# A change to a kernel

A Trainium2 kernel in raw Bass. Each change is traced through the code before it is run; then its result is given, and at the end why.

## The inputs

From the reference program:

~~~python
D_MODEL = 1024
BATCH = 1
SEQ = 512
DEPTH = 1
MIX_WIDTH = D_MODEL
ATT_WIDTH = MIX_WIDTH // 2
ATT_HEAD_DIM = 64
ATT_HEADS = ATT_WIDTH // ATT_HEAD_DIM
ROT_DIM = ATT_HEAD_DIM // 4
ROPE_THETA = 500000.0
MOBA_BLOCK = 256
MOBA_TOPK = 3
Q_CHUNK = 128
MLSTM_WIDTH = MIX_WIDTH - ATT_WIDTH
MLSTM_HEADS = 4
MLSTM_HEAD_DIM = MLSTM_WIDTH // MLSTM_HEADS
MLSTM_CHUNK = 64
CONV_WIDTH = 4
NORM_EPS = 1e-6
IN_SPLITS = (ATT_WIDTH,) * 4 + (MLSTM_WIDTH,) * 5 + (MLSTM_HEADS,) * 2
kernel_name = 'hybrid_moba_mlstm_block'
_drawn_inputs = setup_inputs
def setup_inputs(seed: int = 0) -> dict:
    key = jax.random.key(seed)
    ks = jax.random.split(key, 12)
    f32 = jnp.float32
    nrm = lambda k, shape: jax.random.normal(k, shape, f32)
    in_cols = sum(IN_SPLITS)
    return {
        'x': nrm(ks[0], (BATCH, SEQ, D_MODEL)),
        'pre_norm_g': 1.0 + 0.05 * nrm(ks[1], (DEPTH, D_MODEL)),
        'w_in': nrm(ks[2], (DEPTH, D_MODEL, in_cols)) * D_MODEL ** -0.5,
        'mlstm_i_bias': 0.1 * nrm(ks[3], (DEPTH, MLSTM_HEADS)),
        'mlstm_f_bias': jnp.linspace(3.0, 6.0, MLSTM_HEADS, dtype=f32)[None, :] + 0.01 * nrm(ks[4], (DEPTH, MLSTM_HEADS)),
        'conv_w': nrm(ks[5], (DEPTH, CONV_WIDTH, 2 * MLSTM_WIDTH)) * CONV_WIDTH ** -0.5,
        'conv_b': 0.01 * nrm(ks[6], (DEPTH, 2 * MLSTM_WIDTH)),
        'attn_out_g': 1.0 + 0.05 * nrm(ks[7], (DEPTH, ATT_WIDTH)),
        'mlstm_out_g': 1.0 + 0.05 * nrm(ks[8], (DEPTH, MLSTM_WIDTH)),
        'w_out': nrm(ks[9], (DEPTH, MIX_WIDTH, D_MODEL)) * MIX_WIDTH ** -0.5,
        'post_norm_g': 1.0 + 0.05 * nrm(ks[10], (DEPTH, D_MODEL)),
    }
def setup_inputs(seed=0):
    import zlib
    import numpy as np
    out = dict(_drawn_inputs(seed))
    spreads = {}
    factors = {'mlstm_i_bias': 200.0, 'conv_b': 8.0, 'mlstm_out_g': 12.237, 'attn_out_g': 3.435}
    for name, (base, spread) in spreads.items():
        noise = np.random.default_rng([zlib.crc32(name.encode()), seed]).standard_normal(out[name].shape)
        drawn = base * np.exp(spread * noise) if base else spread * noise
        out[name] = jnp.asarray(drawn.astype(out[name].dtype))
    for name, factor in factors.items():
        out[name] = (out[name] * factor).astype(out[name].dtype)
    return out
~~~

## The kernel

This version passes the check below. Parts that the changes do not touch are left out, as marked.

~~~python
from contextlib import ExitStack
import numpy as np
import concourse.bass as bass
from concourse import mybir
F32 = mybir.dt.float32
F32R = mybir.dt.float32r
ALU = mybir.AluOpType
ACT = mybir.ActivationFunctionType
P = 128
SEQ = 512
D = 1024
NT = SEQ // P
NK = D // P
AW = 512
AH, DH = 8, 64
MH, MD = 4, 128
MV = MD + 2
# ... lines 18 to 26 left out
SLOTS = [("in", "cols", k, MVC) for k in range(NK)]
for _h, _c in enumerate((AZ, AK, AV, AQ)):
    for _m in (MQ, MK):
        SLOTS += [("in", "heads", k, _m + _h * MD) for k in (0, 4)]
    SLOTS += [("in", "cols", k, _c) for k in range(NK)]
for _c in (MZ, MO):
    SLOTS += [("in", "cols", k, _c) for k in range(NK)]
for _r in (4, 0):
    SLOTS += [("out", "cols", _r + k, c * AW) for c in range(2) for k in range(4)]
S_MV, S_AZ, S_AK, S_AV, S_AQ, S_MZ, S_MO, S_OM, S_OA = 0, 12, 24, 36, 48, 56, 64, 72, 80
# ... lines 37 to 42 left out
X_CHUNKS = ((0, 1), (1, 1), (2, 2), (4, 2), (6, 2))
X_OF = [c for c, (_k, _n) in enumerate(X_CHUNKS) for _ in range(_n)]
X_BEFORE = {0: 0, 1: 1, 2: 2, 3: 3, 4: 4}
FIRST_ON_POOL = S_MO
def on_pool(n):
    return n >= FIRST_ON_POOL
R_PRE, R_AG, R_MG, R_CB, R_CW, R_END = 0, 8, 12, 16, 24, 56
F_X = 0
F_E, F_PM, F_ACC, F_U, F_END = 0, 1280, 2304, 4096, 5128
F_SM, F_P, F_YA, F_Y = 0, 1024, 2048, 3072
R_MV, R_QK, R_P, R_KT, R_V, R_SIZE = 0, 4160, 6208, 8768, 12864, 16960
R_PT, R_QT = 0, 4608
P_AT = [0, 512, 896, 1152]
NU = NT * AH
UNITS = [("mv", t) for t in range(NT)]
for _h, _g in enumerate(("az", "ak", "av", "aq")):
    UNITS += [("qk", 2 * _h), ("qk", 2 * _h + 1)] + [(_g, t) for t in range(NT)]
UNITS += [(_g, t) for _g in ("mz", "mo") for t in range(NT)] + [("om", n) for n in range(2 * NT)]
UNIT_SLOT = {("mv", 3): 8, ("az", 3): S_AZ + 8, ("ak", 3): S_AK + 8, ("av", 3): S_AV + 8, ("aq", 3): S_AQ + 8,
             ("mz", 3): S_MZ + 8, ("mo", 3): S_MO + 8, ("om", 3): S_OM + 4, ("om", 7): S_OM + 8}
UNIT_SLOT.update({("qk", n): S_Q[n // 2] + 2 * (n % 2) + 2 for n in range(2 * MH)})
# ... lines 64 to 84 stand in the diff
    for _k in range(NK):
        _at = PART_AT[NK * _n + _k]
        _event(_at, "z_part", _n, _k)
        if _n == NT - 1:
            _event(_at + 1, "cut", S_OM + _k)
    _event(_at + 1, "z", _n)
for _n in range(2 * NT):
    for _k in range(4):
        _at = PART_AT[NT * NK + 4 * _n + _k]
        _event(_at, "om", _n, _k)
# ... lines 95 to 102 stand in the diff
OA_ORDER = ((0, 0, 27), (1, 0, 28), (0, 1, 30), (1, 1, 33), (2, 0, 35), (2, 1, 36), (3, 0, 37), (3, 1, 38))
OA_OF = {(_i, _c): _n for _n, (_i, _c, _at) in enumerate(OA_ORDER)}
# ... lines 105 to 123 stand in the diff
def _sharers():
# ... lines 125 to 143 stand in the diff
    return NT - 1 - u // AH, u % AH
def build(nc, x, pre_g, w_in, i_bias, f_bias, conv_w, conv_b, attn_g, mlstm_g, w_out, post_g, rope, out):
    with ExitStack() as ctx:
        def sb(name, shape, dt=F32):
            return ctx.enter_context(nc.sbuf_tensor(name, shape, dt))
        def sem(name):
            return ctx.enter_context(nc.semaphore(name))
        xT_hi = sb("xT_hi", [P, NK, SEQ], F32R)
        xT_lo = sb("xT_lo", [P, NK, SEQ], F32R)
        w_raw = sb("w_raw", [P, RAW, AW])
        w_hi = sb("w_hi", [P, RING, AW], F32R)
        w_lo = sb("w_lo", [P, RING, AW], F32R)
        farena = sb("farena", [P, F_END])
        rarena = sb("rarena", [P, R_SIZE], F32R)
        silu_az = sb("silu_az", [P, NT, AW])
        gy = sb("gy", [P, 2, NT, AW])
        stage = sb("stage", [P, NT, AW])
        rbc = sb("rbc", [P, SEQ])
        gains = sb("gains", [P, AW])
        ident = sb("ident", [P, P])
        ones = sb("ones", [P, P])
# ... lines 165 to 171 left out
        wg_raw = sb("wg_raw", [P, NK, 8])
        wg_hi = sb("wg_hi", [P, NK, 32], F32R)
        wg_lo = sb("wg_lo", [P, NK, 32], F32R)
# ... lines 175 to 193 left out
        mx = sb("mx", [P, NU])
        rsum = sb("rsum", [P, NU])
        rrec = sb("rrec", [P, NU])
# ... lines 197 to 202 left out
        bank = [ctx.enter_context(nc.psum_tensor(f"bank{i}", [P, 512], F32)) for i in range(8)]
        def f_part(at, *shape):
            n = int(np.prod(shape))
            v = farena[:, at:at + n]
            return v if len(shape) == 1 else v.rearrange("p (a b) -> p a b", a=shape[0]) if len(shape) == 2 \
                else v.rearrange("p (a b c) -> p a b c", a=shape[0], b=shape[1])
        def r_part(at, *shape):
            n = int(np.prod(shape))
            v = rarena[:, at:at + n]
# ... lines 212 to 224 left out
        gate, ym = gy[:, 0], gy[:, 1]
# ... lines 226 to 233 left out
        ya = f_part(F_YA, 2, AW)
# ... lines 235 to 307 left out
        z_done = sem("z_done")
        mz_done = sem("mz_done")
        mz_gated = sem("mz_gated")
# ... lines 311 to 318 left out
        turn_lo = sem("turn_lo")
# ... lines 320 to 333 left out
        masked = sem("masked")
# ... lines 335 to 337 left out
        pt_lo = sem("pt_lo")
# ... lines 339 to 345 left out
        om_done = sem("om_done")
        oa_ps = sem("oa_ps")
        y_done = sem("y_done")
# ... lines 349 to 357 left out
        def projected(eng, *p):
            if p in UNIT_SLOT:
                eng.wait_ge(w_used, UNIT_SLOT[p])
            else:
                eng.wait_ge(proj_ps, sum(1 for q in UNITS[:UNITS.index(p) + 1] if q not in UNIT_SLOT))
        def low_done(eng, n):
            eng.wait_ge(w_lo_done[n % 2], n // 2 + 1)
        def shared(kind, n):
            return bank[SHARED[kind, n][0]]
        def turn_tile(n):
            _, kind, i = TURNS[n]
            return (0, i) if kind == "ym" else (4, NT - 1 - i)
# ... lines 370 to 376 left out
        def _(sp):
# ... lines 378 to 382 left out
            for n, (mat, kind, k, c) in enumerate(SLOTS):
# ... lines 384 to 388 left out
                if kind == "cols":
                    src = w[0, k * P:(k + 1) * P, c:c + AW]
                    dst = w_raw[:, n % RAW, :]
                else:
                    src = w[0, k * P:(k + 4) * P, c:c + MD].rearrange("(k p) c -> p k c", p=P)
                    dst = w_raw[:, n % RAW, :].rearrange("p (k c) -> p k c", k=4)
                sp.dma_start(dst, src).then_inc(raw_in[n % RAW], 16)
                if n == NK - 1:
# ... lines 397 to 402 left out
                if n == S_AV + 4:
# ... lines 404 to 410 left out
            sp.wait_ge(turn_ps, TURN_OF["ya", 1] + 1)
# ... lines 412 to 425 left out
        def _(g):
            def rows_of(p):
                return p.rearrange("o (c p) -> (o c) p", p=P)
            g.memset(ident[:], 0.0).then_inc(cleared, 1)
            g.wait_ge(cleared, 1)
            g.affine_select(out=ident[:], in_=ident[:], compare_op=ALU.not_equal, fill=1.0, base=0,
# ... lines 432 to 454 left out
            def rsqrt(dst, src):
                return g.tensor_tensor(dst, src, mhalf[:, 0:src.shape[1]], ALU.pow)
# ... lines 457 to 476 left out
            def cut(n):
# ... lines 478 to 495 left out
            for b in range(S_MZ + 2, LAST_SLOT + 1):
                cut(b + AHEAD)
                if b == S_MZ + 2:
                    head_rsqrt(2 * MH - 2)
                if b == S_MZ + 4:
                    head_rsqrt(2 * MH - 1)
            def ym_gain(t):
                g.wait_ge(ym_done, 2 * MH)
                g.wait_ge(gain_in, 32)
                g.tensor_tensor(ym[:, t, :], ym[:, t, :], gains[:], ALU.mult).then_inc(ym_gained, 1)
            def ym_gate(t):
                g.wait_ge(mz_gated, t + 1)
                g.wait_ge(ym_gained, t + 1)
                g.tensor_tensor(gate[:, t, :], gate[:, t, :], ym[:, t, :], ALU.mult).then_inc(gate_done, 1)
            def ya_norm(i):
                t = NT - 1 - i
                yv = ya[:, i % 2, :].rearrange("p (h d) -> p h d", h=AH)
                g.wait_ge(rrec_done, i + 1)
                g.wait_ge(ya_summed, 2 * i + 2)
                g.tensor_tensor(yv, yv, rrec[:, AH * i:AH * i + AH].unsqueeze(2).to_broadcast([P, AH, DH]),
                                ALU.mult).then_inc(ya_done, 1)
                g.wait_ge(ya_done, i + 1)
                g.wait_ge(az_gained, t + 1)
                g.tensor_tensor(silu_az[:, t, :], ya[:, i % 2, :], silu_az[:, t, :], ALU.mult).then_inc(ya_gated, 1)
            def y_gain(i, c):
                n = OA_OF[i, c]
                g.wait_ge(post_in, 16)
                g.wait_ge(ssy_done, n + 1)
                g.tensor_tensor(yb[:, i % 2, c * AW:(c + 1) * AW], yb[:, i % 2, c * AW:(c + 1) * AW],
                                post[:, c * AW:(c + 1) * AW], ALU.mult).then_inc(y_gained, 1)
            for s in range(STEPS):
                for kind, what in EVENTS.get(s, ()):
# ... lines 528 to 534 stand in the diff
                        rsqrt(ra[:, i:i + 1], msa[:, i:i + 1]).then_inc(ra_done, 1)
                    elif kind == "y_sq" and i < NT - 1:
                        y_gain(*what)
                    elif kind == "y_fin":
                        g.wait_ge(msy_done, i + 1)
                        rsqrt(ry[:, i:i + 1], msy[:, i:i + 1]).then_inc(ry_done, 1)
                if s < 2:
                    ym_gain(2 * s)
                    ym_gain(2 * s + 1)
                if 3 <= s < 3 + NT:
                    ym_gate(s - 3)
        def az_evac(a, t):
            projected(a, "az", t)
            a.wait_ge(ssx_done, NT)
            a.activation(silu_az[:, t, :], bank[t][:], ACT.Silu, scale=rx[:, t:t + 1]).then_inc(az_done, 1)
        def mz_evac(a, t):
            projected(a, "mz", t)
            a.wait_ge(rx_half_done, 1)
            a.activation(gate[:, t, :], bank[t][:], ACT.Tanh, scale=rx_half[:, t:t + 1]).then_inc(mz_done, 1)
        def z_evac(a, t):
            projected(a, "mo", t)
            a.wait_ge(rx_half_done, 1)
# ... lines 557 to 559 left out
            a.activation(tmp[:, t % 2, :], shared("z", t)[:], ACT.Tanh, scale=rx_half[:, t:t + 1]).then_inc(z_done, 1)
        def om_evac(a, n):
            c, t = n // NT, n % NT
            projected(a, "om", n)
            a.wait_ge(turn_ps, TURN_OF["ym", t] + 1)
            a.wait_ge(ym_gated, t + 1)
            a.activation(y_mlstm[:, c, t, :], shared("om", n)[:], ACT.Copy).then_inc(om_done, 1)
# ... lines 567 to 571 left out
        def _(a):
            def cut(n):
# ... lines 574 to 579 left out
            def x_hi(k):
                a.wait_ge(xt_ps, k + 1)
                a.wait_ge(par_done, 1)
                a.activation(xT_hi[:, k, :], bank[4 + k % 2][:], ACT.Copy, scale=pcol[:, R_PRE + k:R_PRE + k + 1])\
# ... lines 584 to 597 left out
            cut(0)
            x_hi(1)
            cut(1)
            for k in range(2, NK):
                cut(k)
# ... lines 603 to 607 left out
            for n in range(RING, RING + 4):
                cut(n)
# ... lines 610 to 629 left out
                w = SEQ - P * j
                a.wait_ge(pm_done, n + 1)
                if h:
                    a.wait_ge(mpv_ps, 2 * h)
                a.activation(pm_hi[:, P_AT[j]:P_AT[j] + w], pm[:, n % 2, 0:w], ACT.Copy).then_inc(pm_hi_done, 1)
            def k_copy(t):
                projected(a, "ak", t)
                a.activation(keys[:, t, :], bank[t][:], ACT.Copy, scale=rx[:, t:t + 1]).then_inc(k_raw, 1)
            def v_high(t):
                projected(a, "av", t)
                a.activation(v_hl[:, t * AH:(t + 1) * AH, 0:DH], bank[t][:].rearrange("p (h d) -> p h d", h=AH),
                             ACT.Copy, scale=rx[:, t:t + 1]).then_inc(v_hi_done, 1)
            def q_copy(i):
                t = NT - 1 - i
                projected(a, "aq", i)
                a.wait_ge(kt_ps, NT)
                a.activation(queries[:, i, :], bank[i][:], ACT.Copy, scale=rx[:, t:t + 1]).then_inc(q_raw, 1)
            def q_high(i):
                a.wait_ge(qt_ps, i + 1)
                a.activation(qT[:, 2 * i, :], bank[4 + i % 2][:], ACT.Copy).then_inc(qt_hi, 1)
            def turn_high(n):
# ... lines 651 to 657 stand in the diff
                    cut(b + AHEAD - 2)
                    cut(b + AHEAD - 1)
                if b == S_MZ + 1:
                    for i in range(NT):
                        q_copy(i)
                cut(b + AHEAD)
                if b == S_QK:
                    a.wait_ge(onep_done, 1)
                    a.activation(rows[0], rows[2], ACT.Ln).then_inc(ln_done, 1)
                if b == S_QK + 7:
                    a.wait_ge(aT_done, 1)
                    a.activation(emt[:], bank[6][:, 0:NT * 32].rearrange("p (t c) -> p t c", t=NT)[:, :, 16:16 + MH],
                                 ACT.Exp).then_inc(emt_done, 1)
                for h in range(MH):
                    if b - 2 in PE_ST and PE_ST[b - 2][0] == h:
                        pm_high(*PE_ST[b - 2])
                    for c in range(2):
                        if b == S_Q[h] + 2 * c + 5:
                            conv_silu(2 * h + c)
                        if b == ST_AT[h] + c:
                            decays(h, 2 * c)
                            decays(h, 2 * c + 1)
                for c in range(2):
                    for t in (2 * c, 2 * c + 1):
                        if b == S_AK - 3 + c:
                            az_evac(a, t)
                        if b == S_AV - 3 + c:
                            k_copy(t)
                        if b == S_AQ - 3 + c:
# ... lines 687 to 694 stand in the diff
                for kind, done in (("ya", ssa_done), ("y", ssy_done)):
                    if squares[kind]:
                        a.wait_ge(done, squares[kind])
            def exp_of(s):
                n = (unit(s)[0] + 1) * P
                a.wait_ge(masked, s + 1)
                if s >= 2:
                    a.wait_ge(pt_ps, s - 1)
                a.activation(prob[:, s % 2, 0:n], sm[:, s % 2, 0:n], ACT.Exp, scale=-1.0, bias=mx[:, s:s + 1],
                             accum_out=rsum[:, s:s + 1]).then_inc(prob_done, 1)
            def pt_high(u):
                n = (unit(u)[0] + 1) * P
                a.wait_ge(pt_ps, u + 1)
                if u >= 2:
                    a.wait_ge(pv_ps, u - 1)
                a.activation(pT[:, 2 * (u % 2), 0:n], bank[4 + u % 2][:, 0:n], ACT.Copy).then_inc(pt_hi, 1)
            for s in range(STEPS):
                events = EVENTS.get(s, ())
                for kind, what in events:
                    if kind == "mz":
                        mz_evac(a, *what)
                    elif kind == "z":
                        z_evac(a, *what)
                    elif kind == "om_out":
                        om_evac(a, *what)
                    elif kind == "cut":
                        cut(*what)
                if LAG_T <= s < NU + LAG_T:
                    pt_high(s - LAG_T)
                if s < NU:
                    exp_of(s)
# ... lines 726 to 734 stand in the diff
                        junk_free()
                        squares["ya"] += 1
                        a.activation(gains[:], ya[:, i % 2, :], ACT.Square,
                                     accum_out=ssa[:, i:i + 1]).then_inc(ssa_done, 1)
                    elif kind == "y_sq":
                        i, c = what
                        a.wait_ge(y_done, OA_OF[i, c] + 1)
                        junk_free()
                        squares["y"] += 1
                        a.activation(gains[:], yb[:, i % 2, c * AW:(c + 1) * AW], ACT.Square,
                                     accum_out=ssy[:, 2 * i + c:2 * i + c + 1]).then_inc(ssy_done, 1)
        @block.vector
        def _(v):
            links = [0]
            def link(ins):
                links[0] += 1
                ins.then_inc(vchain, 1)
                v.wait_ge(vchain, links[0])
            def f32(ap):
                return ap.bitcast(F32)
            def cut(n):
# ... lines 756 to 769 left out
            def x_low(k):
                v.wait_ge(xt_hi, k + 1)
                v.scalar_tensor_tensor(out=xT_lo[:, k, :], in0=bank[4 + k % 2][:],
                                       scalar=pcol[:, R_PRE + k:R_PRE + k + 1], in1=f32(xT_hi[:, k, :]), op0=ALU.mult,
                                       op1=ALU.subtract).then_inc(xt_lo, 1)
            x_low(0)
            cut(0)
            x_low(1)
            cut(1)
            for k in range(2, NK):
                cut(k)
# ... lines 781 to 783 left out
            for q in range(2):
                raw = wg_raw[:, :, 4 * q:4 * q + 4].unsqueeze(2).to_broadcast([P, NK, NT, MH])
# ... lines 786 to 798 left out
            for t in range(NT):
                v.tensor_scalar(rbc[:, t * P:(t + 1) * P], ident[:], rx[:, t:t + 1], None,
                                ALU.mult).then_inc(diag_done, 1)
            cut(RING)
            cut(RING + 1)
# ... lines 804 to 814 left out
            cut(RING + 2)
            cut(RING + 3)
# ... lines 817 to 876 left out
            def pm_low(h, j):
# ... lines 878 to 880 left out
                part = (slice(None), slice(P_AT[j], P_AT[j] + w))
                v.tensor_tensor(pm_lo[part], pm[:, n % 2, 0:w], f32(pm_hi[part]), ALU.subtract).then_inc(pm_lo_done, 1)
# ... lines 883 to 902 left out
            def head_norm(n):
# ... lines 904 to 907 left out
                for q in range(2):
                    ins = v.tensor_scalar(ym[:, t0 + q, h * MD:(h + 1) * MD], pv[:, q, 0:MD], mva[:, q, 0:1],
                                          hsc[:, q:q + 1], ALU.subtract, ALU.mult)
                ins.then_inc(ym_done, 1)
            def rope(buf, t):
                xs = buf.rearrange("p (h d) -> p h d", h=AH)
                ra_, rb = (rtmp[:, q, :].rearrange("p (h d) -> p h d", h=AH) for q in range(2))
                def table(at, n):
                    return rope_sb[:, t, at:at + n].unsqueeze(1).to_broadcast([P, AH, n])
# ... lines 917 to 920 left out
            def kt_low(t):
                part = (slice(None), slice(None), slice(t * P, (t + 1) * P))
                v.wait_ge(kt_hi, t + 1)
                v.tensor_tensor(kT_lo[part], bank[4 + t % 2][:].rearrange("p (k c) -> p k c", k=4), f32(kT_hi[part]),
                                ALU.subtract).then_inc(kt_lo, 1)
            def v_low(t):
                part = v_hl[:, t * AH:(t + 1) * AH]
                v.wait_ge(v_hi_done, t + 1)
                v.scalar_tensor_tensor(out=part[:, :, DH:], in0=bank[t][:].rearrange("p (h d) -> p h d", h=AH),
                                       scalar=rx[:, t:t + 1], in1=f32(part[:, :, 0:DH]), op0=ALU.mult,
# ... lines 931 to 943 left out
            def q_low(i):
                v.wait_ge(qt_hi, i + 1)
                v.tensor_tensor(qT[:, 2 * i + 1, :], bank[4 + i % 2][:], f32(qT[:, 2 * i, :]),
                                ALU.subtract).then_inc(qt_lo, 1)
            for b in range(S_QK, LAST_SLOT + 1):
                if b == S_QK:
                    cut(b + AHEAD - 2)
                    cut(b + AHEAD - 1)
                if b - 2 in PE_ST:
                    weighted(*PE_ST[b - 2])
                cut(b + AHEAD)
# ... lines 955 to 963 left out
                        .then_inc(aT_done, 1)
                if b - 3 in PE_ST:
                    pm_low(*PE_ST[b - 3])
                if b - 3 in PE_PV:
                    head_norm(2 * PE_PV[b - 3][0] + PE_PV[b - 3][1])
                if b - 2 in PE_PV:
                    head_stats(2 * PE_PV[b - 2][0] + PE_PV[b - 2][1])
                for h in range(MH):
                    for c in range(2):
                        if b == S_Q[h] + 2 * c + 6:
                            qk_low(2 * h + c)
                        if b == S_Q[h] + 2 * c + 3:
                            conv_in(2 * h + c)
                            conv(2 * h + c)
                for c in range(2):
                    if b == S_AQ - 3 + c:
                        v_low(2 * c)
                        v_low(2 * c + 1)
                if S_AV - 2 <= b < S_AV - 2 + NT:
                    k_rope(b - S_AV + 2)
                if KT_AT + 2 <= b < KT_AT + 2 + NT:
# ... lines 985 to 997 stand in the diff
                v.scalar_tensor_tensor(out=gate[:, t, :], in0=gate[:, t, :], scalar=1.0, in1=bank[t][:], op0=ALU.add,
                                       op1=ALU.mult).then_inc(mz_gated, 1)
            def z_gate(t):
                v.wait_ge(z_done, t + 1)
                v.wait_ge(gate_done, t + 1)
                v.scalar_tensor_tensor(out=ym[:, t, :], in0=tmp[:, t % 2, :], scalar=1.0, in1=gate[:, t, :], op0=ALU.add,
                                       op1=ALU.mult).then_inc(ym_gated, 1)
            def ya_half(i, q):
                v.wait_ge(pv_ps, AH * i + 4 * q + 4)
                if i >= 2:
                    v.wait_ge(ssa_done, i - 1)
                    v.wait_ge(ya_gated, i - 1)
                v.tensor_reduce(ya[:, i % 2, :].rearrange("p (h d) -> p h d", h=AH)[:, 4 * q:4 * q + 4, :],
                                bank[2 + q][:].rearrange("p (h a d) -> p h d a", h=4, a=2), mybir.AxisListType.X,
                                ALU.add).then_inc(ya_summed, 1)
            def mask(s):
                n = (unit(s)[0] + 1) * P
                v.wait_ge(score_ps, s + 1)
                if s >= 2:
                    v.wait_ge(prob_done, s - 1)
                v.tensor_tensor_reduce(sm[:, s % 2, 0:n], bank[6 + s % 2][:, 0:n], causal[:, SEQ - n:], -Q_SCALE,
                                       BIG, ALU.add, ALU.min, mx[:, s:s + 1]).then_inc(masked, 1)
            def pt_low(u):
                n = (unit(u)[0] + 1) * P
                v.wait_ge(pt_hi, u + 1)
                v.tensor_tensor(pT[:, 2 * (u % 2) + 1, 0:n], bank[4 + u % 2][:, 0:n], f32(pT[:, 2 * (u % 2), 0:n]),
                                ALU.subtract).then_inc(pt_lo, 1)
            def ya_whole(i):
# ... lines 1026 to 1032 stand in the diff
                yv = ya[:, i % 2, :].rearrange("p (h d) -> p h d", h=AH)
                v.tensor_tensor(yv, yv, rrec[:, AH * i:AH * i + AH].unsqueeze(2).to_broadcast([P, AH, DH]),
                                ALU.mult).then_inc(ya_done, 1)
                v.wait_ge(ya_done, i + 1)
                v.wait_ge(az_gained, NT - i)
                v.tensor_tensor(silu_az[:, t, :], ya[:, i % 2, :], silu_az[:, t, :], ALU.mult).then_inc(ya_gated, 1)
            def ya_scale(i):
                v.wait_ge(ssa_done, i + 1)
                v.tensor_scalar(msa[:, i:i + 1], ssa[:, i:i + 1], 1.0 / AW, EPS, ALU.mult, ALU.add).then_inc(msa_done, 1)
            def y_sum(i, c):
                n, cols = OA_OF[i, c], slice(c * AW, (c + 1) * AW)
                v.wait_ge(oa_ps, n + 1)
                v.wait_ge(om_done, 2 * NT)
                v.wait_ge(ra_done, i + 1)
                if i >= 2:
                    v.wait_ge(out_ready, 2 * (i - 1))
                v.scalar_tensor_tensor(out=yb[:, i % 2, cols], in0=shared("oa", n)[:], scalar=ra[:, i:i + 1],
                                       in1=y_mlstm[:, c, NT - 1 - i, :], op0=ALU.mult, op1=ALU.add).then_inc(y_done, 1)
                if i == NT - 1:
                    v.wait_ge(y_done, n + 1)
                    v.wait_ge(post_in, 16)
                    v.wait_ge(ym_gated, NT)
                    v.tensor_tensor(yg[:, cols], yb[:, i % 2, cols], post[:, cols], ALU.mult).then_inc(y_gained, 1)
            def y_mean(i):
                v.wait_ge(ssy_done, OA_OF[i, 1] + 1)
                link(v.tensor_scalar(msy[:, i:i + 1], ssy[:, 2 * i:2 * i + 1], ssy[:, 2 * i + 1:2 * i + 2], 1.0 / D,
                                     ALU.add, ALU.mult))
                v.tensor_scalar(msy[:, i:i + 1], msy[:, i:i + 1], EPS, None, ALU.add).then_inc(msy_done, 1)
            def y_out(i):
                v.wait_ge(ry_done, i + 1)
                v.wait_ge(xr_in[i], 16)
                v.wait_ge(y_gained, OA_OF[i, 1] + 1)
                for c in range(2):
                    cols = slice(c * AW, (c + 1) * AW)
                    v.scalar_tensor_tensor(out=xr[i][:, cols], in0=(yg if i == NT - 1 else yb[:, i % 2])[:, cols],
                                           scalar=ry[:, i:i + 1], in1=xr[i][:, cols], op0=ALU.mult,
                                           op1=ALU.add).then_inc(out_ready, 1)
            for s in range(STEPS):
                events = EVENTS.get(s, ())
                if s < NU:
                    mask(s)
                for kind, what in events:
                    if kind == "mz":
                        mz_gate(*what)
                    elif kind == "z":
                        z_gate(*what)
                if LAG_T <= s < NU + LAG_T:
                    pt_low(s - LAG_T)
# ... lines 1081 to 1088 stand in the diff
                    elif kind == "ya":
                        ya_whole(*what)
                    elif kind == "ya_ms":
                        ya_scale(*what)
                    elif kind == "y":
                        y_sum(*what)
                    elif kind == "y_fin":
                        y_mean(*what)
                    elif kind == "y_end":
                        y_out(*what)
        @block.tensor
        def _(pe):
            def product(o, hi, lo, m_hi, m_lo, start, stop):
                pe.matmul(o, hi, m_hi, start=start, stop=False)
                pe.matmul(o, hi, m_lo, start=False, stop=False)
                return pe.matmul(o, lo, m_hi, start=False, stop=stop)
            def x_part(k, t):
                cols = slice(t * P, (t + 1) * P)
                return xT_hi[:, k, cols], xT_lo[:, k, cols]
            def w_part(n, cols=slice(0, AW)):
                return w_hi[:, n % RING, cols], w_lo[:, n % RING, cols]
            pe.wait_ge(ident_done, 1)
            pe.wait_ge(par_in, 16)
            pe.transpose(bank[6][:, 0:R_AG], prow[:], ident[0:R_AG, 0:R_AG]).then_inc(par_ps, 1)
            def turn_x(k):
# ... lines 1114 to 1116 left out
                for t in range(NT):
                    mm = pe.transpose(bank[4 + k % 2][:, t * P:(t + 1) * P], x_sb[:, t, k * P:(k + 1) * P], ident[:])
                mm.then_inc(xt_ps, 1)
            def by_slot(n, k, nk, part, free):
                low_done(pe, n)
                for t in range(NT):
                    if k == 0:
                        free(t)
                    mm = product(bank[t][:], *part(k, t), *w_part(n), k == 0, k == nk - 1)
                    if k == nk - 1 and t < NT - 1:
                        mm.then_inc(proj_ps, 1)
                mm.then_inc(w_used, 1)
            def mv_slot(k):
                pe.wait_ge(xt_lo, k + 1)
                by_slot(k, k, NK, x_part, lambda t: None)
            def gate_rows_of():
                pe.wait_ge(wg_done, 2)
                pe.wait_ge(xt_lo, NK)
                for k in range(NK):
                    mm = product(bank[7][0:32, :], wg_hi[:, k, :], wg_lo[:, k, :], xT_hi[:, k, :], xT_lo[:, k, :],
                                 k == 0, k == NK - 1)
                mm.then_inc(gate_ps, 1)
            def parameter_cols():
                pe.wait_ge(par2_in, 64)
                pe.wait_ge(par_done, 1)
                pe.transpose(bank[6][:, 0:R_END - R_AG], prow2[:], ident[0:R_END - R_AG, 0:R_END - R_AG])\
                    .then_inc(par2_ps, 1)
            def bias_cols():
                pe.wait_ge(par_done, 2)
                pe.wait_ge(bias32_done, 2)
                for q in range(2):
                    mm = pe.transpose(bank[6][0:16, q * P:(q + 1) * P], bias32[:, 16 * q:16 * q + 16], ident[:])
                mm.then_inc(bias_ps, 1)
            def rx_rows():
                pe.wait_ge(consts, 1)
                pe.wait_ge(xt_lo, NK)
                for t in range(NT):
                    pe.wait_ge(diag_done, t + 1)
                    mm = pe.matmul(bank[5][:, t * P:(t + 1) * P], ones[:], rbc[:, t * P:(t + 1) * P], start=True,
                                   stop=True)
                mm.then_inc(rbc_ps, 1)
            def gate_cols():
                pe.wait_ge(grows_done, 1)
                for t in range(NT):
                    pe.transpose(bank[6][:, 32 * t:32 * t + 16], rows[5][:, t * P:(t + 1) * P], ident[0:16, 0:16])
                    mm = pe.transpose(bank[6][:, 32 * t + 16:32 * t + 32], rows[0][:, t * P:(t + 1) * P],
                                      ident[0:16, 0:16])
                mm.then_inc(gcol_ps, 1)
            def head_scores(h, j):
# ... lines 1166 to 1173 left out
                src = slice(j * P, (j + 1) * P)
                product(bank[6][:, 0:SEQ - j * P], qk_hi[:, 1, src], qk_lo[:, 1, src],
                        qk_hi[:, 0, j * P:], qk_lo[:, 0, j * P:], True, True).then_inc(st_ps, 1)
            def head_values(h, half):
# ... lines 1178 to 1182 left out
                for q in range(2):
                    t = 2 * half + q
                    for j in range(t + 1):
                        w = slice(P_AT[j] + (t - j) * P, P_AT[j] + (t - j + 1) * P)
                        mm = product(bank[7 - half][:, MV * q:MV * (q + 1)], pm_hi[:, w], pm_lo[:, w],
                                     mv_hi[:, j, h, :], mv_lo[:, j, h, :], j == 0, j == t)
                mm.then_inc(mpv_ps, 1)
# ... lines 1190 to 1197 left out
            for k in range(2, NK):
# ... lines 1199 to 1204 left out
            mv_slot(NK - 1)
            pe.wait_ge(gate_sb, 1)
            pe.matmul(bank[7][0:16, :], ident[0:32, 16:32], gate_rows, start=True, stop=True).then_inc(fgate_ps, 1)
            def qk_slot(b, n, first):
                low_done(pe, b)
                if first:
                    if n == 0:
                        pe.wait_ge(xt_lo, NK)
                    elif n == 1:
# ... lines 1214 to 1218 left out
                for kk in range(4):
                    k = 4 * (not first) + kk
                    mm = product(bank[4 + n % 2][:], *w_part(b, slice(kk * P, (kk + 1) * P)), xT_hi[:, k, :],
                                 xT_lo[:, k, :], k == 0, k == NK - 1)
                mm.then_inc(w_used, 1)
            def turn_k(t):
# ... lines 1225 to 1229 left out
                for k in range(4):
                    mm = pe.transpose(bank[4 + t % 2][:, k * P:(k + 1) * P], keys[:, t, k * P:(k + 1) * P], ident[:])
                mm.then_inc(kt_ps, 1)
            def turn_q(i):
# ... lines 1234 to 1238 left out
                for k in range(4):
                    mm = pe.transpose(bank[4 + i % 2][:, k * P:(k + 1) * P], queries[:, i, k * P:(k + 1) * P], ident[:])
                mm.then_inc(qt_ps, 1)
            def mz_slot(b):
                by_slot(b, b - S_MZ, NK, x_part, lambda t: pe.wait_ge(q_raw, t + 1))
            for b in range(S_QK, LAST_SLOT):
                if b < S_MZ and (b - S_QK) % 12 < 4:
                    n = 2 * ((b - S_QK) // 12) + (b - S_QK) % 12 // 2
                    qk_slot(b, n, b % 2 == 0)
                elif b < S_AK:
                    by_slot(b, b - S_AZ, NK, x_part, lambda t: pe.wait_ge(mv_lo_done, t + 1))
                elif b < S_AV:
                    by_slot(b, b - S_AK, NK, x_part, lambda t: pe.wait_ge(az_done, t + 1))
                elif b < S_AQ:
                    by_slot(b, b - S_AV, NK, x_part, lambda t: pe.wait_ge(k_raw, t + 1))
                elif b < S_MZ:
                    by_slot(b, b - S_AQ, NK, lambda k, i: x_part(k, NT - 1 - i), lambda i: pe.wait_ge(v_lo_done, i + 1))
                else:
                    mz_slot(b)
                if b == S_QK + 5:
                    gate_cols()
                mlstm(b)
                if KT_AT <= b < KT_AT + NT:
                    turn_k(b - KT_AT)
                if QT_AT <= b < QT_AT + NT:
# ... lines 1264 to 1270 stand in the diff
                    low_done(pe, slot)
                if k == 0:
                    shared_free("z", n)
                mm = product(shared("z", n)[:], *x_part(k, t), *w_part(slot), k == 0, k == NK - 1)
                if t == NT - 1:
                    mm.then_inc(w_used, 1)
                elif k == NK - 1:
                    mm.then_inc(proj_ps, 1)
            def om_part(n, k):
                t, slot = n % NT, S_OM + 4 * (n // NT) + k
                pe.wait_ge(turn_lo, TURN_OF["ym", t] + 1)
                low_done(pe, slot)
                if k == 0:
                    shared_free("om", n)
                mm = product(shared("om", n)[:], *x_part(k, t), *w_part(slot), k == 0, k == 3)
                if t == NT - 1:
                    mm.then_inc(w_used, 1)
                elif k == 3:
                    mm.then_inc(proj_ps, 1)
# ... lines 1290 to 1299 stand in the diff
                pe.wait_ge(turn_lo, TURN_OF["ya", i] + 1)
                low_done(pe, S_OA + k)
                if kk == 0:
                    shared_free("oa", OA_OF[i, c])
                mm = product(shared("oa", OA_OF[i, c])[:], *x_part(4 + kk, NT - 1 - i), *w_part(S_OA + k), kk == 0,
                             kk == 3)
                if kk == 3:
                    mm.then_inc(oa_ps, 1)
            def pair_scores(s):
                t, h = unit(s)
                i, n = s // AH, (t + 1) * P
                pe.wait_ge(qt_lo, i + 1)
                if s < 2:
# ... lines 1313 to 1318 stand in the diff
                    for q, half in enumerate(rows_of):
                        lhs = qT[half, 2 * i + (step == 2), cols]
                        keys_of = kT_lo if step == 1 else kT_hi
                        mm = pe.matmul(bank[6 + q][:, 0:n], lhs, keys_of[half, h // 2, 0:n], start=step == 0,
                                       stop=step == 2)
                        if step == 2:
                            mm.then_inc(score_ps, 1)
            for s in range(STEPS):
                events = EVENTS.get(s, ())
                if s < NU and s % 2 == 0:
                    pair_scores(s)
                u = s - LAG_T
                if 0 <= u < NU:
                    t, h = unit(u)
                    pe.wait_ge(prob_done, u + 1)
                    if u >= 2:
                        pe.wait_ge(pt_lo, u - 1)
                    else:
                        pe.wait_ge(qt_lo, NT)
                    for j in range(t + 1):
                        mm = pe.transpose(bank[4 + u % 2][:, j * P:(j + 1) * P], prob[:, u % 2, j * P:(j + 1) * P],
                                          ident[:])
                    mm.then_inc(pt_ps, 1)
                for kind, what in events:
                    if kind == "turn":
                        turn(*what)
                for kind, what in events:
                    if kind == "slot":
                        mz_slot(*what)
                    elif kind == "q_T":
                        turn_q(*what)
                    elif kind == "z_part":
                        z_part(*what)
                    elif kind == "om":
                        om_part(*what)
                    elif kind == "oa":
                        oa(*what)
                u = s - LAG_PV
                if 0 <= u < NU:
                    t, h = unit(u)
                    pe.wait_ge(pt_lo, u + 1)
                    pe.wait_ge(v_lo_done, NT)
                    if u == 0:
                        pe.wait_ge(mz_gated, NT)
                    if h % 4 == 0 and u >= AH:
                        pe.wait_ge(ya_summed, 2 * (u // AH) - 1 + h // 4)
                    for j in range(t + 1):
                        cols = slice(j * P, (j + 1) * P)
                        for q in range(2):
                            mm = pe.matmul(bank[2 + h // 4][:, h % 4 * P:(h % 4 + 1) * P], pT[:, 2 * (u % 2) + q, cols],
                                           v_hl[:, j * AH + h, :], start=j + q == 0, stop=j == t and q == 1)
                    mm.then_inc(pv_ps, 1)
# ... lines 1371 to 1388 left out
~~~

## The check

Each version is built for the chip and then run in the instruction-level simulator with its race detector on. The run must end, and the outputs must be finite and agree with the reference within bounds. A version can fail by a data race, a semaphore race, a deadlock, NaN or inf, wrong values, a read of memory that it has not written, or a refusal by the build. The simulator fills memory that was never written with NaN and refuses most reads of bytes that still belong to an earlier tile.

## Change 1, to the kernel above

~~~diff
--- before.py
+++ after.py
@@ -64,21 +64,22 @@
 ST_AT = [S_Q[h] + (10, 8, 8, 8)[h] for h in range(MH)]
 PE_ST = {ST_AT[h] + j: (h, j) for h in range(MH) for j in range(NT)}
 PE_PV = {ST_AT[h] + NT + 2 * q: (h, q) for h in range(MH) for q in range(2)}
-KT_AT, QT_AT = S_AV + 1, S_MZ + 4
+KT_AT, QT_AT = S_AV + 1, S_MZ + 3
 LAST_SLOT = S_MO - 2
 LAG_T, LAG_PV = 2, 3
 EVENTS = {}
-PRIORITY = ("mz", "z", "om_out", "cut", "slot", "z_part", "om", "oa", "q_T", "ya_half", "ya", "ya_sq", "ya_ms", "y_sq",
-            "y_fin", "y_end", "y", "turn")
+PRIORITY = ("mz", "mz_late", "z", "om_out", "cut", "slot", "z_part", "om", "oa", "q_T", "q_out", "ya_half", "y", "ya", "y_sq", "ya_sq",
+            "ya_ms", "y_fin", "y_end", "turn")
 def _event(step, kind, *what):
     EVENTS.setdefault(step, []).append((kind, what))
 for _n in range(2):
     _event(_n, "slot", LAST_SLOT + _n)
-    _event(_n, "q_T", 2 + _n)
+    _event(_n, "q_out", 2 + _n)
+_event(0, "q_T", 3)
 for _n in range(3):
     _event(_n, "cut", LAST_SLOT + AHEAD + 1 + _n)
 for _t in range(NT):
-    _event(2 + _t // 2, "mz", _t)
+    _event(1 + _t // 2, "mz" if _t >= 2 else "mz_late", _t)
 PART_AT = [s for s in range(2, 18) for _ in range(2)] + [s for s in range(18, 22) for _ in range(3)] + [
     s for s in range(22, 27) for _ in range(4)]
 for _n in range(NT):
@@ -95,8 +96,9 @@
         if _n % NT == NT - 1:
             _event(_at + 1, "cut", S_OA + 4 * (_n // NT) + _k)
     _event(_at + 1, "om_out", _n)
-TURNS = sorted([(PART_AT[NK * _t + NK - 1] + 3, "ym", _t) for _t in range(NT)] + [(21, "ya", 0), (24, "ya", 1),
-                                                                                  (30, "ya", 2), (36, "ya", 3)])
+TURNS = sorted([(PART_AT[NK * _t + NK - 1] + 4, "ym", _t) for _t in range(NT)] + [(23, "ya", 0), (25, "ya", 1),
+                                                                                  (31, "ya", 2), (36, "ya", 3)])
+TURN_BANK = 6
 TURN_OF = {_turn[1:]: _n for _n, _turn in enumerate(TURNS)}
 for _n, _turn in enumerate(TURNS):
     _event(_turn[0], "turn", _n)
@@ -105,19 +107,18 @@
 for _i, _c, _at in OA_ORDER:
     for _k in range(4):
         _event(_at, "oa", _i, 4 * _c + _k)
-    _late = int(_at < NU + LAG_PV)
-    _event(_at + _late, "y", _i, _c)
-    _event(_at + _late, "y_sq", _i, _c)
-    if _c:
-        _event(_at + _late + 1, "y_fin", _i)
-        _event(_at + 2 * _late + 1, "y_end", _i)
+    _event(_at + int(_at < 35), "y", _i, _c)
+    _event(_at + 1, "y_sq", _i, _c)
+for _i, (_mean, _end) in enumerate(((33, 34), (35, 36), (37, 37), (39, 39))):
+    _event(_mean, "y_fin", _i)
+    _event(_end, "y_end", _i)
 for _i in range(NT):
     _s = AH * _i + AH - 1 + LAG_PV
     _late = int(_i < NT - 1)
     _event(_s - 3, "ya_half", _i)
     _event(_s + _late, "ya", _i)
-    _event(_s + 2 * _late, "ya_sq", _i)
-    _event(_s + 1 + 2 * _late, "ya_ms", _i)
+    _event(_s + 1 + 3 * _late, "ya_sq", _i)
+    _event(_s + 2 + 3 * _late, "ya_ms", _i)
 STEPS = max(EVENTS) + 1
 for _s in EVENTS:
     EVENTS[_s].sort(key=lambda e: PRIORITY.index(e[0]))
@@ -125,19 +126,14 @@
     where, last, now = {}, {0: ("mz", 0), 1: ("mz", 1)}, 1
     starts = {"z_part": "z", "om": "om", "oa": "oa"}
     for s in range(STEPS):
-        turned = False
-        events = EVENTS.get(s, ())
-        for kind, what in [e for e in events if e[0] == "turn"] + [e for e in events if e[0] in starts]:
-            if kind == "turn":
-                user, at, turned = (kind, what[0]), 1 - now, True
-            elif what[-1] % (NK if kind == "z_part" else 4) == 0:
+        for kind, what in [e for e in EVENTS.get(s, ()) if e[0] in starts]:
+            if what[-1] % (NK if kind == "z_part" else 4) == 0:
                 user = (starts[kind], OA_OF[what[0], what[1] // 4] if kind == "oa" else what[0])
-                now = at = now if turned else 1 - now
-                turned = False
-            else:
-                continue
-            where[user] = (at, last[at])
-            last[at] = user
+                if user == ("oa", OA_OF[NT - 1, 0]):
+                    last.update({4: ("pt", NU - 2), 5: ("pt", NU - 1)})
+                now = 1 - now % 4 + 4 * (user[0] == "oa" and user[1] >= OA_OF[NT - 1, 0])
+                where[user] = (now, last[now])
+                last[now] = user
     return where
 SHARED = _sharers()
 def unit(u):
@@ -528,7 +524,7 @@
                     i = what[0]
                     if kind == "cut":
                         cut(i)
-                    elif kind == "ya" and i < NT - 1:
+                    elif kind == "ya" and i < NT - 2:
                         ya_norm(i)
                     elif kind == "ya_ms":
                         g.wait_ge(msa_done, i + 1)
@@ -651,7 +647,7 @@
                 k, t = turn_tile(n)
                 a.wait_ge(turn_ps, n + 1)
                 projected(a, "mo", t)
-                a.activation(xT_hi[:, k:k + 4, t * P:(t + 1) * P], shared("turn", n)[:].rearrange("p (k c) -> p k c", k=4),
+                a.activation(xT_hi[:, k:k + 4, t * P:(t + 1) * P], bank[TURN_BANK][:].rearrange("p (k c) -> p k c", k=4),
                              ACT.Copy).then_inc(turn_hi, 1)
             for b in range(S_QK, LAST_SLOT + 1):
                 if b == S_QK:
@@ -687,8 +683,8 @@
                             v_high(t)
                 if KT_AT + 2 <= b < KT_AT + 2 + NT:
                     kt_high(a, b - KT_AT - 2)
-                if QT_AT + 1 <= b:
-                    q_high(b - QT_AT - 1)
+                if QT_AT + 2 <= b:
+                    q_high(b - QT_AT - 2)
             squares = {"ya": 0, "y": 0}
             def junk_free():
                 a.wait_ge(ym_gained, NT)
@@ -726,9 +722,11 @@
                 for kind, what in events:
                     if kind == "turn":
                         turn_high(*what)
+                    elif kind == "mz_late":
+                        mz_evac(a, *what)
                 for kind, what in events:
                     i = what[0]
-                    if kind == "q_T":
+                    if kind == "q_out":
                         q_high(i)
                     elif kind == "ya_sq":
                         a.wait_ge(ya_done, i + 1)
@@ -985,13 +983,13 @@
                     kt_low(b - KT_AT - 2)
                 if S_MZ + 2 <= b < S_MZ + 2 + NT:
                     q_rope(b - S_MZ - 2)
-                if QT_AT + 1 <= b:
-                    q_low(b - QT_AT - 1)
+                if QT_AT + 2 <= b:
+                    q_low(b - QT_AT - 2)
             def turn(n):
                 k, t = turn_tile(n)
                 part = (slice(None), slice(k, k + 4), slice(t * P, (t + 1) * P))
                 v.wait_ge(turn_hi, n + 1)
-                v.tensor_tensor(xT_lo[part], shared("turn", n)[:].rearrange("p (k c) -> p k c", k=4), f32(xT_hi[part]),
+                v.tensor_tensor(xT_lo[part], bank[TURN_BANK][:].rearrange("p (k c) -> p k c", k=4), f32(xT_hi[part]),
                                 ALU.subtract).then_inc(turn_lo, 1)
             def mz_gate(t):
                 v.wait_ge(mz_done, t + 1)
@@ -1026,7 +1024,7 @@
                 t = NT - 1 - i
                 ya_half(i, 1)
                 v.reciprocal(rrec[:, AH * i:AH * i + AH], rsum[:, AH * i:AH * i + AH]).then_inc(rrec_done, 1)
-                if i < NT - 1:
+                if i < NT - 2:
                     return
                 v.wait_ge(rrec_done, i + 1)
                 v.wait_ge(ya_summed, 2 * i + 2)
@@ -1081,8 +1079,10 @@
                 for kind, what in events:
                     if kind == "turn":
                         turn(*what)
+                    elif kind == "mz_late":
+                        mz_gate(*what)
                 for kind, what in events:
-                    if kind == "q_T":
+                    if kind == "q_out":
                         q_low(*what)
                     elif kind == "ya_half":
                         ya_half(*what, 0)
@@ -1264,7 +1264,7 @@
                     turn_q(b - QT_AT)
             def shared_free(kind, n):
                 before, m = SHARED[kind, n][1]
-                pe.wait_ge({"mz": mz_gated, "z": z_done, "om": om_done, "oa": y_done, "turn": turn_lo}[before], m + 1)
+                pe.wait_ge({"mz": mz_gated, "z": z_done, "om": om_done, "oa": y_done, "pt": pt_lo}[before], m + 1)
             def z_part(n, k):
                 t, slot = n, S_MO + k
                 if t == 0:
@@ -1290,10 +1290,10 @@
             def turn(n):
                 _, kind, i = TURNS[n]
                 pe.wait_ge(ym_gated if kind == "ym" else ya_gated, i + 1)
-                shared_free("turn", n)
+                pe.wait_ge(masked, min(TURNS[n][0], NU))
                 src = ym[:, i] if kind == "ym" else silu_az[:, NT - 1 - i]
                 for k in range(4):
-                    mm = pe.transpose(shared("turn", n)[:, k * P:(k + 1) * P], src[:, k * P:(k + 1) * P], ident[:])
+                    mm = pe.transpose(bank[TURN_BANK][:, k * P:(k + 1) * P], src[:, k * P:(k + 1) * P], ident[:])
                 mm.then_inc(turn_ps, 1)
             def oa(i, k):
                 c, kk = k // 4, k % 4
@@ -1313,6 +1313,7 @@
                     pe.wait_ge(ym_done, 2 * MH)
                 else:
                     pe.wait_ge(masked, s)
+                    pe.wait_ge(turn_lo, sum(1 for turn_at in TURNS if turn_at[0] < s))
                 cols = slice(h // 2 * P, (h // 2 + 1) * P)
                 rows_of = [slice(0, DH), slice(DH, 2 * DH)]
                 for step in range(3):
~~~

### Trace

1. The hunks, in order.
- Constants: `QT_AT` becomes `S_MZ + 3` = 59. `PRIORITY` gains "mz_late" and "q_out", and "y" moves ahead of "ya", "y_sq", "y_fin" and "y_end". mz runs at steps 1 and 2; `q_T` keeps only tile 3.
- `TURNS`: new steps, and bank 6 for every turn.
- `y_sq`, `y_fin`, `y_end`, `ya_sq` and `ya_ms` get new steps.
- `_sharers`: turns leave banks 0/1; oa 6 and 7 go to banks 4/5 after "pt".
- Pool: `ya_norm` only for i < 2; DVE takes i = 2 and 3.
- ACT and DVE: turn reads `bank[TURN_BANK]`, `q_high`/`q_low` start at `QT_AT + 2`, and mz_late and q_out handlers appear.
- PE: `shared_free` maps pt to `pt_lo`; turn waits on `masked`; `pair_scores` waits on `turn_lo`.

2. Turns, by hand. `PART_AT` at indices 7, 15, 23, 31 is 5, 9, 13, 17, so the ym turns fall at 9, 13, 17, 21; the ya turns at 23, 25, 31, 36. Can a turn overwrite scores not yet masked? `pair_scores(s)` fills bank 6 with unit s at even s. At odd step T bank 6 holds unit T-1, and `masked >= T` covers it. An even T below 32 would fail, but there is none; T = 36 waits for 32.

3. Can the next scores overwrite a turn? `pair_scores(10)` waits for `turn_lo >= 1`, and `pair_scores(26)` for 6. Between turns 31 and 36 there are no scores, but `oa(2, k)` at step 35 waits for `turn_lo >= 7` on PE before turn 36. Bank 6 is ordered.

4. Does turn deadlock? At T = 9 DVE runs `mask(9)` and `pt_low(7)` before `turn`; ACT runs `pt_high(7)` and `exp_of(9)` before `turn_high`; PE needs `masked >= 9` and `ym_gated >= 1`, the latter from z at step 6. For ya 2 at 31, gating is at step 27; for ya 3 at 36, at step 34. om 2 starts at step 20 after turn 17, and om 3 at step 22 after turn 21. No cycle.

5. Query turns. PE loops b = 59, 60, 61 for tiles 0, 1, 2, and step 0 does tile 3. ACT and DVE do tiles 0, 1 at b = 61, 62, then `q_out` 2, 3 at steps 0, 1. All four appear once and in order. `q_rope(i)` runs at b = 58 + i, before each turn. The first lines of `turn_q` are left out, so its bank 4/5 wait is not visible. Prob transposes u < 2 wait for `qt_lo >= NT`, met in step 1.

6. mz. Slot 63 is PE's work at step 1. ACT and DVE handle tiles 0, 1 later in that step and 2, 3 at step 2, so `mz_done` and `mz_gated` keep tile order. The first z part at step 2 waits for `mz_gated >= 1`, and the values product at step 3 for `mz_gated >= NT`. Ordered.

7. Shared banks. With `now` 0 or 1 before oa 6, oa 6 and 7 take the two banks 4 and 5 in some order. Bank 4 waits for `pt_lo >= 31`, bank 5 for 32, matching `4 + u % 2`. oa 5 at step 36 waits for y_done from oa 3, whose y runs at 34. These close.

8. `ya_whole(2)` moved to DVE at step 27. Question: can its increments of `ya_done` or `ya_gated` stand in for Pool's second? DVE's turn at step 25 waits for `turn_hi`, which follows PE's `ya_gated >= 2`. Pool's two are therefore complete first, and `az_gained >= 2` matches t = 1. Buffer `ya[:, 0]` is guarded by `ssa_done >= 1` (`ya_sq(0)` at 14). Ordered.

9. Tail. y steps are 28, 29, 31, 34, 35, 36, 37, 38; y_sq 28, 29, 31, 34, 36, 37, 38, 39; y_fin 33, 35, 37, 39; y_end 34, 36, 37, 39. Every wait points to an earlier step or to another engine's independent work: `y_sum(3,0)` needs `out_ready >= 4` from y_end(1) at 36, and y_fin(2) needs `ssy_done >= 6` from ACT at 37. No hang.

10. `y_gained` has two incrementers: Pool `y_gain` for n = 0..5, and DVE inside `y_sum` when `i == NT - 1`, for n = 6, 7. At step 37 DVE holds y(3,0), y_fin(2), y_end(2). By the old `PRIORITY` y_end came before y, so `v.wait_ge(y_gained, 6)` preceded DVE's own increment. Now y(3,0) runs first.

11. Is DVE's n = 6 increment ordered after Pool's n = 5 one? y(3,0) waits on `oa_ps`, `om_done`, `ra_done >= 4` (Pool, step 36), `out_ready >= 4`, `y_done`, `post_in` and `ym_gated`. Pool's `y_gain(2,1)` belongs to step 37 and needs `ssy_done >= 6` from ACT. Nothing joins them. The value 6 can thus be five Pool increments plus DVE's own, and the wait for 6 no longer identifies the gain of `yb[:, 0, 512:1024]`.

12. Does another line cover it? `y_out(2)` first waits for `ry_done >= 3`, raised by Pool's rsqrt after `y_gain(2,1)` in program order. The Trainium skill's GPSIMD page says a core starts instruction N+1 after its own share of N, and completion needs all eight cores; that makes the gained data very likely present. The data is thus probably right, yet the sixth and seventh increments of `y_gained` stay unordered across engines. Whether a detector accepts the indirect cover is the open point.

13. Weighing. Banks, turns, query tiles and the ya move are ordered. The one weakened order is `y_gained` at step 37: its threshold 6 can be reached by either engine's increment. A semaphore race is the leading forecast, with a pass as the rival if `ry_done` is credited.

Verdict before the run: it fails with a semaphore race (chance of passing: 42 in 100).

### Result

The version passed the check. It also gave the right result on a Trainium2 chip.

## Why change 1 passed

A near version deadlocked:

~~~text
DeadlockException: Deadlock detected!
simulate(): machine quiescent with 8 timeline(s) still parked — deadlock:
  Core 0: DVE waits for PL, PL waits for DVE.
  Core 0: DVE is stuck at I-2339 (EventSemaphore, just before kernel.py:1047): ra_done (Sem208) is 3 and must be >= 4. PL I-484 (TensorTensor, kernel.py:452) would add 1, but PL is stuck at it.
  Core 0: PL is stuck at I-484 (TensorTensor, kernel.py:452): msa_done (Sem207) is 3 and must be >= 4. DVE I-2346 (TensorScalarPtr, kernel.py:1039) would add 1, but comes 4 instructions after I-2339, where DVE is stuck.
[cut]
~~~

From that version to this one:

~~~diff
--- before.py
+++ after.py
@@ -118,6 +118,6 @@
     _event(_s - 3, "ya_half", _i)
     _event(_s + _late, "ya", _i)
-    _event(_s + 2 + 2 * _late, "ya_sq", _i)
-    _event(_s + 3 + 2 * _late, "ya_ms", _i)
+    _event(_s + 1 + 3 * _late, "ya_sq", _i)
+    _event(_s + 2 + 3 * _late, "ya_ms", _i)
 STEPS = max(EVENTS) + 1
 for _s in EVENTS:
~~~

The tight place is tile 3. `PRIORITY` now puts "y" ahead of "ya_ms", so DVE, which runs its queue in order, would meet `y_sum(3, 0)` before `ya_scale(3)` if both shared a step. `y_sum` holds `v.wait_ge(ra_done, i + 1)`; Pool raises `ra_done` only after `g.wait_ge(msa_done, i + 1)`, and `msa_done` comes from `ya_scale`.

For i = 3, `_s` = 34 and `_late` = 0. `_event(_s + 2 + 3 * _late, "ya_ms", _i)` gives step 36, while y(3,0) is at 37 because `int(_at < 35)` adds nothing.

The near version's `_s + 3 + 2 * _late` gives 37. There I-2339 stops on `ra_done` at 3, Pool's I-484 waits for `msa_done` 4, and I-2346 stands behind I-2339: the reported cycle. For i < 3 both forms give `_s + 4` and `_s + 5`, so only tile 3 differs. The deciding rule, that an engine stuck on a wait never reaches its own later increment, comes from the code and the message.

`y_gained` also holds. `y_out(2)` first waits for `ry_done` 3, raised by Pool after `y_gain(2, 1)`.

The trace in hindsight. The forecast in step 13 went wrong; the facts in steps 11 and 12 hold. "Nothing joins them" is true of the two increments of `y_gained`, but what matters is what DVE has waited for before the wait for 6. Step 12 found the cover: `v.wait_ge(ry_done, i + 1)` stands before it, and Pool's "y_sq" sorts ahead of "y_fin". Both Pool operations are printed as covering the same rows, so each core does its share of the gain before its share of the rsqrt, and completion needs all eight cores. When the wait for 6 is reached the gain is already in. Step 13 still ranked this a race.

Step 9 declared "Every wait points to an earlier step or to another engine's independent work" without listing `ra_done` and `msa_done`. The sentence is also too broad: `y_out(2)` waits for `ry_done` 3, which Pool raises only after DVE's own `y_mean(2)` in the same step 37, and this holds only because "y_fin" sorts ahead of "y_end". Step 11 gave "`ra_done >= 4` (Pool, step 36)" without deriving it or noting that "y" now precedes "ya_ms" on DVE. Computing `_s + 2 + 3 * _late` for i = 3 against y(3,0) at 37 would have shown the one-step margin.

To carry over. When a change reorders event priorities and shifts steps, compute for each tile, the last above all, whether a consumer's wait comes ahead of its producer chain's link on the same engine in the same step. When two engines increment one semaphore, check what the waiting engine has already waited for before calling the threshold ambiguous.
